# A change to a kernel

A Trainium2 kernel in raw Bass. Each change is traced through the code before it is run; then its result is given, and at the end why.

## The inputs

From the reference program:

~~~python
D_MODEL = 1024
BATCH = 1
SEQ = 2048
DEPTH = 1
MIX_WIDTH = D_MODEL
RWKV_WIDTH = MIX_WIDTH // 2
POOL_WIDTH = MIX_WIDTH - RWKV_WIDTH
HEAD_DIM = 64
RWKV_HEADS = RWKV_WIDTH // HEAD_DIM
DECAY_LORA = 64
AAA_LORA = 64
GATE_LORA = 128
POOL_WINDOWS = (2, 4, 8, 16)
POOL_GROUPS = len(POOL_WINDOWS)
POOL_GROUP_DIM = POOL_WIDTH // POOL_GROUPS
RWKV_COLS = 3 * RWKV_WIDTH + DECAY_LORA + AAA_LORA + GATE_LORA
IN_COLS = RWKV_COLS + POOL_WIDTH
RWKV_SPLITS = (RWKV_WIDTH, 2 * RWKV_WIDTH, 3 * RWKV_WIDTH,
               3 * RWKV_WIDTH + DECAY_LORA, 3 * RWKV_WIDTH + DECAY_LORA + AAA_LORA)
D_FF = 2816
CONV_WIDTH = 3
NORM_EPS = 1e-6
GN_EPS = 64e-5
kernel_name = 'hymba_rwkv7_pool_convffn'
_drawn_inputs = setup_inputs
def setup_inputs(seed: int = 0) -> dict:
    key = jax.random.key(seed)
    ks = jax.random.split(key, 24)
    n = lambda k, s: jax.random.normal(k, s, jnp.float32)
    L = DEPTH
    return {
        'x': n(ks[0], (BATCH, SEQ, D_MODEL)),
        'pre_mix_norm': 1.0 + 0.05 * n(ks[1], (L, D_MODEL)),
        'w_in': n(ks[2], (L, D_MODEL, IN_COLS)) * D_MODEL ** -0.5,
        'mu_shift': jax.random.uniform(ks[3], (L, RWKV_COLS), jnp.float32),
        'w0': -1.0 + 0.5 * n(ks[4], (L, RWKV_WIDTH)),
        'w_decay_up': n(ks[5], (L, DECAY_LORA, RWKV_WIDTH)) * 0.5 * DECAY_LORA ** -0.5,
        'a0': 0.1 * n(ks[6], (L, RWKV_WIDTH)),
        'w_aaa_up': n(ks[7], (L, AAA_LORA, RWKV_WIDTH)) * 0.5 * AAA_LORA ** -0.5,
        'w_gate_up': n(ks[8], (L, GATE_LORA, RWKV_WIDTH)) * GATE_LORA ** -0.5,
        'k_k': 0.85 + 0.05 * n(ks[9], (L, RWKV_WIDTH)),
        'k_a': 1.0 + 0.05 * n(ks[10], (L, RWKV_WIDTH)),
        'r_k': 0.1 * n(ks[11], (L, RWKV_HEADS, HEAD_DIM)),
        'ln_x_w': 1.0 + 0.05 * n(ks[12], (L, RWKV_WIDTH)),
        'ln_x_b': 0.01 * n(ks[13], (L, RWKV_WIDTH)),
        'w_pool': n(ks[14], (L, POOL_GROUPS, POOL_GROUP_DIM, POOL_GROUP_DIM)) * POOL_GROUP_DIM ** -0.5,
        'pool_scale': 1.0 + 0.05 * n(ks[15], (L, POOL_WIDTH)),
        'w_out': n(ks[16], (L, MIX_WIDTH, D_MODEL)) * MIX_WIDTH ** -0.5,
        'post_mix_norm': 1.0 + 0.05 * n(ks[17], (L, D_MODEL)),
        'pre_ffn_norm': 1.0 + 0.05 * n(ks[18], (L, D_MODEL)),
        'w_up': n(ks[19], (L, D_MODEL, 2 * D_FF)) * D_MODEL ** -0.5,
        'conv_w': n(ks[20], (L, CONV_WIDTH, 2 * D_FF)) * CONV_WIDTH ** -0.5,
        'conv_b': 0.01 * n(ks[21], (L, 2 * D_FF)),
        'w_down': n(ks[22], (L, D_FF, D_MODEL)) * D_FF ** -0.5,
        'post_ffn_norm': 1.0 + 0.05 * n(ks[23], (L, D_MODEL)),
    }
def setup_inputs(seed=0):
    import zlib
    import numpy as np
    out = dict(_drawn_inputs(seed))
    spreads = {}
    factors = {'k_k': 8.0, 'ln_x_b': 8.0, 'conv_b': 6.668}
    for name, (base, spread) in spreads.items():
        noise = np.random.default_rng([zlib.crc32(name.encode()), seed]).standard_normal(out[name].shape)
        drawn = base * np.exp(spread * noise) if base else spread * noise
        out[name] = jnp.asarray(drawn.astype(out[name].dtype))
    for name, factor in factors.items():
        out[name] = (out[name] * factor).astype(out[name].dtype)
    return out
~~~

## The kernel

This version passes the check below. Parts that the changes do not touch are left out, as marked.

~~~python
import math
from contextlib import ExitStack
import numpy as np
import concourse.bass as bass
from concourse import mybir
F32 = mybir.dt.float32
F32R = mybir.dt.float32r
ALU = mybir.AluOpType
ACT = mybir.ActivationFunctionType
AX = mybir.AxisListType
P = 128
D_MODEL, SEQ = 1024, 2048
RWKV_WIDTH, POOL_WIDTH, HEAD_DIM = 512, 512, 64
# ... lines 14 to 19 left out
TB = 512
BLOCKS = SEQ // TB
# ... lines 22 to 24 left out
PAIRS = RWKV_WIDTH // P
SHIFTED = 14
LORA, GATE, K0, R0, V0, POOL0 = 0, 1, 2, 6, 10, 14
HALO = 16
C = 32
SC = P
CH = SC // C
UNITS = PAIRS * CH
DBL = UNITS // 2
# ... lines 34 to 36 left out
CONSTS = {}
def _layout():
    at = 0
# ... lines 40 to 64 left out
def const_view(a, name):
    at, size, shape = CONSTS[name]
    v = a["consts"][:, at:at + size]
    return v.rearrange("p (a b) -> p a b", b=shape[1]) if len(shape) == 2 else v
class Steps:
    def __init__(self, eng, sem, base=0):
        self.eng, self.sem, self.base, self.n = eng, sem, base, 0
# ... lines 72 to 75 left out
    def wait(self, n=None):
# ... lines 77 to 80 left out
ONE = 1
# ... lines 82 to 91 left out
def phase_project(nc, a, scr):
    ctx, sems = ExitStack(), []
    with ctx:
        def sb(name, shape, dt=F32):
            return ctx.enter_context(nc.sbuf_tensor("p1_" + name, shape, dt))
        def sem(name):
            sems.append(nc.alloc_semaphore("p1_" + name))
            return sems[-1]
# ... lines 100 to 105 left out
        RING = 4
# ... lines 107 to 109 left out
        inv = sb("inv", [P, C, C])
        prod = sb("prod", [P, C * C // 4])
        above = sb("above", [P, C, C])
# ... lines 113 to 120 left out
        ident = sb("ident", [P, P])
# ... lines 122 to 144 left out
        s_const = sem("constants_built")
# ... lines 146 to 149 left out
        s_sq = sem("rms_root")
# ... lines 151 to 163 left out
        s_inv = sem("inverse_ready")
        s_ist = sem("inverse_stored")
# ... lines 166 to 172 left out
        s_gr = sem("gate_read")
# ... lines 174 to 205 left out
        s_ab = sem("ab_gram_done")
# ... lines 207 to 219 left out
        STEPS = C - 2
        PARTS = (0, 12, 20, STEPS)
        POOL_GROUP = (3, 2, 1, 0)
# ... lines 223 to 233 left out
        with nc.Block() as block:
# ... lines 235 to 251 left out
                def load_ab(k):
                    sp.wait_ge(s_abst, ONE + 16 * CH * (k + 1))
                    sp.wait_ge(s_ist, ONE + k * 16)
                    sp.dma_start(inv[:, :, :], scr["ab"][bass.ds(k, 1)].rearrange("b m s t -> (b m) s t")).then_inc(s_abl, 16)
                def store_inv(k):
                    sp.wait_ge(s_inv, ONE + k + 1)
                    sp.dma_start(scr["inv"][bass.ds(k, 1)].rearrange("b m s t -> (b m) s t"), inv[:, :, :]).then_inc(s_ist, 16)
# ... lines 259 to 529 left out
            def _(dve):
                POOL_STEPS = sum(g + 1 for g in range(PAIRS))
# ... lines 532 to 673 left out
            def _(pe):
# ... lines 675 to 693 left out
                def gram(b, r):
# ... lines 695 to 701 left out
                    for g in range(2):
                        tok = slice((2 * r + g) * P, (2 * r + g) * P + P)
# ... lines 704 to 708 left out
                    last.then_inc(s_ab, 1)
# ... lines 710 to 713 left out
                def small(b, pair):
# ... lines 715 to 735 left out
                    if pair == 5:
                        pe.wait_ge(s_gr, ONE + b + 1)
# ... lines 738 to 773 left out
                pe.wait_ge(s_const, ONE + 1)
# ... lines 775 to 797 left out
def phase_recur(nc, a, scr):
    ctx, sems = ExitStack(), []
    with ctx:
        def sb(name, shape, dt=F32):
            return ctx.enter_context(nc.sbuf_tensor("p2_" + name, shape, dt))
        def sem(name):
            sems.append(ctx.enter_context(nc.semaphore("p2_" + name)))
            return sems[-1]
        H = HEAD_DIM
        N = SEQ // SC
        BATCH = TB // SC
        STEPS = C - 2
        FIRST = BLOCKS - 2
        def two(name, shape):
            return [sb(f"{name}{i}", shape) for i in range(2)]
        ar = [sb(f"ar{i}", [P, 2, PAIRS, SC]) for i in range(BATCH)]
# ... lines 814 to 819 left out
        am = two("am", [P, UNITS, 2 * C])
        ark = [sb(f"ark{i}", [P, UNITS, 2 * C]) for i in range(BATCH)]
        bkt = two("bkt", [P, UNITS, P])
        uv = [sb(f"uv{i}", [P, CH, PAIRS, H]) for i in range(BATCH)]
        atm = [sb(f"atm{i}", [P, CH // 2, PAIRS, 2 * H]) for i in range(BATCH)]
        y = two("y", [P, DBL, H])
        inv = sb("inv", [P, C, C])
        prod = sb("prod", [P, C * C // 4])
        xt = [sb(f"xt{i}", [P, DBL, 2, C]) for i in range(BATCH)]
        z0 = sb("z0", [P, DBL, H])
        st = [[sb(f"st{p}{c}", [P, PAIRS, H]) for c in range(CH)] for p in range(2)]
        sumst = sb("sumst", [P, PAIRS, H])
        y2 = sb("y2", [P, DBL, H])
        stat = sb("stat", [P, 4, DBL])
        mo = sb("mo", [P, PAIRS, SC])
        geps = sb("geps", [P, 1])
        ident = sb("ident", [P, P])
        strict = sb("strict", [P, 2, C])
        causal = sb("causal", [P, 2, C])
        above = sb("above", [P, C, C])
        lnw = sb("lnw", [P, PAIRS])
        lnb = sb("lnb", [P, PAIRS])
        bank = ctx.enter_context(nc.psum_tensor("p2_bank", [P, 8, 512], F32))
        SB, YB, GB, ROT = 2, 3, 4, (6, 7)
        ubank = [bank[:, n, :].rearrange("p (c j v) -> p c j v", c=2, j=PAIRS) for n in range(2)]
# ... lines 845 to 854 stand in the diff
        s_inv = sem("inverse_ready")
        s_ist = sem("inverse_stored")
        s_xt = [sem(f"inverse_blocks{i}_loaded") for i in range(BATCH)]
        s_v = [sem(f"v_rows{i}_loaded") for i in range(2)]
        s_a = [sem(f"a_rows{i}_loaded") for i in range(2)]
        s_zero = sem("a_rows_zeroed")
        s_xz = sem("inverse_blocks_zeroed")
        s_full = [sem(f"turn_bank{b}_full") for b in ROT]
        s_read = [sem(f"turn_bank{b}_read") for b in ROT]
        s_z = sem("z_done")
# ... lines 865 to 869 left out
        s_yd = sem("y_done")
        s_yh = sem("y_upper_heads")
        s_yr = sem("y_read")
        s_gn = sem("norm_step")
        s_yc = sem("y_centred")
        s_yc2 = sem("y_normed")
        s_sq = sem("y_squared")
        s_var = sem("y_var")
        s_sd = sem("y_deviation")
        s_add = sem("bonus_added")
# ... lines 880 to 886 stand in the diff
        def vrows(e):
            return urows(1 - e)
        def quad(e, h):
            return slice(64 * e + 32 * h, 64 * e + 32 * h + 32)
        def half(h):
            return slice(H * h, H * h + H)
# ... lines 893 to 920 stand in the diff
            t, k = job(i, name)
            eng.wait_ge(s_read[t], ONE + k + 1)
        def wait_full(eng, i, name):
            t, k = job(i, name)
            eng.wait_ge(s_full[t], ONE + k + 1)
        credit(nc, sems)
        with nc.Block() as block:
            @block.sync
            def _(sp):
# ... lines 930 to 959 stand in the diff
                        tok = bass.ds(n * SC, SC)
                        sp.wait_ge(s_bk, ONE + n * 8)
                        for dst, key in ((bt, "bt"), (kt, "kt")):
# ... lines 963 to 970 stand in the diff
                                sp.dma_start(uv[far][quad(1 - e, h), :, :, :].rearrange("s (c e) j v -> s e c (j v)", e=2)[:, e], vrow[n, e, h]
                                             ).then_inc(s_v[p], 16)
                        if i == -2:
                            sp.wait_ge(s_zero, ONE + 1)
                        sp.wait_ge(s_a[p], ONE + n // 2 * 128)
                        for e in range(2):
                            for h in range(2):
                                for c2 in range(2):
                                    sp.dma_start(atm[far][quad(e, h), c2, :, half(h)], arow[n, e, h][:, c2].rearrange("s (j k) -> s j k", k=H)
# ... lines 980 to 997 stand in the diff
            def _(gp):
# ... lines 999 to 1017 stand in the diff
                                    off = 64 * kind + 32 * h2
                                    nc.gpsimd.tensor_copy(
# ... lines 1020 to 1031 stand in the diff
            def _(act):
# ... lines 1033 to 1039 stand in the diff
                        act.wait_ge(s_full[t], ONE + k + 1)
                        for out_ap, in_ap in copies:
                            last = nc.scalar.activation(out_ap, in_ap(bank[:, ROT[t], :]), ACT.Copy)
                        last.then_inc(s_read[t], 1)
                    def wide(n):
                        return lambda v: v.rearrange("p (u k) -> p u k", k=n)
                    def read_u(c4):
                        e = c4 % 2
                        act.wait_ge(s_p1, ONE + i * CH + c4 + 1)
                        nc.scalar.activation(uv[slot - 1][urows(e), c4, :, :], ubank[p][urows(e), c4 // 2, :, :], ACT.Copy).then_inc(s_u, 1)
                    def read_bk(n):
# ... lines 1051 to 1081 stand in the diff
                            last = nc.scalar.activation(mo[:, j, :], bank[:, ROT[t], j * SC:(j + 1) * SC], ACT.Identity,
# ... lines 1083 to 1093 stand in the diff
                LINKS = 2 * STEPS + 1
                def first_step(k):
                    dve.wait_ge(s_ab, ONE + (k - FIRST) * 16 + 32)
                    st = Steps(dve, s_step, (k - FIRST) * LINKS)
                    st.link(nc.vector.tensor_tensor(inv[:, :, :], inv[:, :, :], above[:, :, :], ALU.mult))
                def steps(k, lo, hi):
                    st = Steps(dve, s_step, (k - FIRST) * LINKS)
                    st.n = 1 + 2 * lo
                    for step in range(lo, hi):
                        s = STEPS - step
                        n, m = s, C - 1 - s
                        pv = prod[:, 0:n * m].rearrange("p (s t) -> p s t", t=m)
                        st.link(nc.vector.tensor_tensor(pv, inv[:, 0:n, s:s + 1].to_broadcast([P, n, m]),
                                                        inv[:, s:s + 1, s + 1:C].to_broadcast([P, n, m]), ALU.mult))
# ... lines 1108 to 1125 stand in the diff
                            return
                        if part == 0:
                            first_step(kb)
                        else:
                            lo, hi = ((part - 1) * STEPS // (PARTS - 1), part * STEPS // (PARTS - 1))
                            steps(kb, lo, hi)
                            if part == PARTS - 1:
                                last_step(kb)
                    def advance(c4):
                        n = i * CH + c4 + 1
                        dve.wait_ge(s_s, ONE + n)
                        update = bank[:, SB, 0:PAIRS * H].rearrange("p (j v) -> p j v", v=H)
                        if c4 % 2 == 0:
                            nc.vector.tensor_tensor(st[p][c4 + 1][:, :, :], update, st[p][c4][:, :, :], ALU.add).then_inc(s_sn, 1)
                            dve.wait_ge(s_sn, ONE + n)
                        else:
                            nc.vector.tensor_tensor(sumst[:, :, :], update, st[p][c4][:, :, :], ALU.add).then_inc(s_sum, 1)
                            at = i * 2 + c4 // 2
# ... lines 1144 to 1192 stand in the diff
            def _(pe):
# ... lines 1194 to 1202 stand in the diff
                        pe.wait_ge(s_read[t], ONE + k)
                        for n in range(count):
                            last = matmul(bank[:, ROT[t], :], n)
                        last.then_inc(s_full[t], 1)
                    def z():
                        for c2 in range(2):
                            for j in range(PAIRS):
                                for e in range(2):
                                    last = nc.tensor.matmul(ubank[q][urows(e), c2, j, :], xt[slot][urows(e), j * 2 + c2, :, :].rearrange("p h t -> p (h t)"),
                                                            z0[urows(e), j * 2 + c2, :], start=c2 + j == 0, stop=True, skip_group_check=True)
                        last.then_inc(s_z, 1)
                    def from_state(c4):
                        pe.wait_ge(s_sn, ONE + i * CH + c4)
                        for j in range(PAIRS):
                            last = nc.tensor.matmul(ubank[p][urows(c4 % 2), c4 // 2, j, :], w[p][:, j, c4, :], st[p][c4][:, j, :],
                                                    start=False, stop=True, skip_group_check=True)
                        last.then_inc(s_p1, 1)
                    def to_state(c4):
                        pe.wait_ge(s_u, ONE + i * CH + c4 + 1)
                        for j in range(PAIRS):
                            for h2 in range(2):
# ... lines 1224 to 1250 stand in the diff
                            for k in range(2):
                                last = nc.tensor.matmul(bank[64 * k:64 * k + 64, GB + j // 2, at:at + 2 * C], bk[p][:, j, u, 64 * k:64 * k + 64],
# ... lines 1253 to 1305 stand in the diff
                            t, k = job(i, f"w{e}")
                            pe.wait_ge(s_read[t], ONE + k)
                            banks.append(bank[:, ROT[t], :])
                        for d in range(DBL):
                            for e in range(2):
                                last = nc.tensor.matmul(banks[e][:, d * 2 * C:(d + 1) * 2 * C], atm[slot][urows(e), d % 2, d // 2, :],
                                                        xt[slot][urows(e), d, :, :], start=True, stop=True)
# ... lines 1313 to 1319 stand in the diff
                iterations(body)
def phase_mix_out(nc, a, scr):
    ctx, sems = ExitStack(), []
    with ctx:
        def sb(name, shape, dt=F32):
            return ctx.enter_context(nc.sbuf_tensor("p3_" + name, shape, dt))
        def two(name, shape, dt=F32):
            return [sb(f"{name}{i}", shape, dt) for i in range(2)]
        def sem(name):
            sems.append(ctx.enter_context(nc.semaphore("p3_" + name)))
            return sems[-1]
        N = SEQ // P
        HALF = D_MODEL // TB
# ... lines 1333 to 1350 left out
        ident = sb("ident", [P, P])
        bank = ctx.enter_context(nc.psum_tensor("p3_bank", [P, 8, 512], F32))
        s_par = sem("params_loaded")
        s_const = sem("eps_written")
# ... lines 1355 to 1363 left out
        s_sq = sem("squares_summed")
# ... lines 1365 to 1388 left out
        with nc.Block() as block:
            @block.sync
            def _(sp):
                for k in range(KT):
                    sp.dma_start(w_raw[:, k, :], a["w_out"][0, k * P:(k + 1) * P, :]).then_inc(s_w[k], 16)
                    if k < 2:
                        sp.dma_start(m_raw[k][:, :, :], scr["mix"][:, :, k * P:(k + 1) * P]).then_inc(s_m[k], 16)
                    if k == 0:
# ... lines 1397 to 1399 left out
                        sp.dma_start(ident[:, :], const_view(a, "ident")).then_inc(s_par, 16)
                def body(t, p):
                    if not isinstance(t, int) or t < N - 2:
                        sp.wait_ge(s_mh, ONE + t + 1)
                        sp.wait_ge(s_ml, ONE + t + 1)
                        sp.dma_start(m_raw[p][:, :, :], scr["mix"][:, :, bass.ds(t * P + 2 * P, P)]).then_inc(s_m[p], 16)
# ... lines 1406 to 1408 left out
                    sp.dma_start(x[p][:, :], xv[bass.ds(t, 1), :, :].rearrange("t p d -> p (t d)")).then_inc(s_x[p], 16)
                tiles(nc.sync, body)
                for p in range(2):
                    sp.wait_ge(s_sx[p], ONE + N * 8)
                    sp.wait_ge(s_sh[p], ONE + N * 8)
                    sp.wait_ge(s_sl[p], ONE + N * 8)
            @block.gpsimd
            def _(gp):
                nc.gpsimd.memset(eps[:, :], NORM_EPS).then_inc(s_const, 1)
                for k in range(KT):
                    if k % 2 == 0:
                        gp.wait_ge(s_wh, ONE + k + 1)
                        nc.gpsimd.tensor_tensor(w_lo[:, k, :], w_raw[:, k, :], w_hi[:, k, :].bitcast(F32), ALU.subtract).then_inc(s_wl, 1)
                    if k < 2:
                        gp.wait_ge(s_mh, ONE + k + 1)
                        nc.gpsimd.tensor_tensor(m_lo[k][:, :, :], m_raw[k][:, :, :], m_hi[k][:, :, :].bitcast(F32), ALU.subtract).then_inc(s_ml, 1)
                def low_h(t, p):
                    gp.wait_ge(s_hh, ONE + t + 1)
                    if later(t):
                        gp.wait_ge(s_sl[p], ONE + (t - p) * 8)
                    nc.gpsimd.tensor_tensor(h_lo[p][:, :, :], h[p][:, :, :], h_hi[p][:, :, :].bitcast(F32), ALU.subtract).then_inc(s_hl, 1)
                def body(t, p):
                    if not isinstance(t, int) or t < N - 2:
                        gp.wait_ge(s_mh, ONE + t + 3)
# ... lines 1433 to 1438 left out
            def _(act):
                def high_m(t, p):
# ... lines 1441 to 1443 left out
                    nc.scalar.activation(m_hi[p][:, :, :], m_raw[p][:, :, :], ACT.Copy).then_inc(s_mh, 1)
                def high_h(t, p):
# ... lines 1446 to 1448 left out
                    nc.scalar.activation(h_hi[p][:, :, :], h[p][:, :, :], ACT.Copy).then_inc(s_hh, 1)
                    act.wait_ge(s_hh, ONE + t + 1)
                    act.dma_start(scr["h_hi"][:, :, bass.ds(t * P, P)], h_hi[p][:, :, :].bitcast(F32)).then_inc(s_sh[p], 16)
                def store_low(t, p):
                    act.wait_ge(s_hl, ONE + t + 1)
                    act.dma_start(scr["h_lo"][:, :, bass.ds(t * P, P)], h_lo[p][:, :, :].bitcast(F32)).then_inc(s_sl[p], 16)
                for k in range(KT):
                    act.wait_ge(s_w[k], ONE + 16)
                    nc.scalar.activation(w_hi[:, k, :], w_raw[:, k, :], ACT.Copy).then_inc(s_wh, 1)
# ... lines 1458 to 1488 left out
            def _(dve):
# ... lines 1490 to 1493 left out
                def turn(t, p):
                    dve.wait_ge(s_tr, ONE + t + 1)
                    if later(t):
                        dve.wait_ge(s_hh, ONE + t - 1)
                        dve.wait_ge(s_hl, ONE + t - 1)
                    nc.vector.tensor_tensor(h[p][:, :, :], bank[:, 4 + 2 * p:6 + 2 * p, :].rearrange("p b (k t) -> p (b k) t", t=P),
                                            gain[:, :].unsqueeze(2).to_broadcast([P, KT, P]), ALU.mult).then_inc(s_h, 1)
# ... lines 1501 to 1516 left out
            def _(pe):
# ... lines 1518 to 1542 left out
def phase_ffn(nc, a, scr, out):
    ctx, sems = ExitStack(), []
    with ctx:
        def sb(name, shape, dt=F32):
            return ctx.enter_context(nc.sbuf_tensor("p4_" + name, shape, dt))
        def two(name, shape, dt=F32):
            return [sb(f"{name}{i}", shape, dt) for i in range(2)]
        def sem(name):
            sems.append(ctx.enter_context(nc.semaphore("p4_" + name)))
            return sems[-1]
        HALF = D_MODEL // TB
# ... lines 1554 to 1578 left out
        ident = acc[:, 1, 0:P]
        bank = ctx.enter_context(nc.psum_tensor("p4_bank", [P, 8, 512], F32))
        cw_bank = bank[:, 4, 0:TAPS * 2 * FF].rearrange("p (t s f) -> p s f t", s=2, f=FF)
        s_par = sem("params_loaded")
        s_const = sem("zeros_written")
# ... lines 1584 to 1593 left out
        s_sq = sem("squares_summed")
# ... lines 1595 to 1906 left out
    scr = {k: scratch(k, (P, PAIRS, SEQ)) for k in ("rt", "at", "bt", "kt", "bonus", "g")}
    for k in ("vT", "aT"):
        scr[k] = scratch(k, (SEQ, RWKV_WIDTH))
    for k in ("ab", "inv"):
        scr[k] = scratch(k, (BLOCKS, P, C, C))
# ... lines 1912 to 1932 left out
~~~

## The check

Each version is built for the chip and then run in the instruction-level simulator with its race detector on. The run must end, and the outputs must be finite and agree with the reference within bounds. A version can fail by a data race, a semaphore race, a deadlock, NaN or inf, wrong values, a read of memory that it has not written, or a refusal by the build. The simulator fills memory that was never written with NaN and refuses most reads of bytes that still belong to an earlier tile.

## Change 1, to the kernel above

~~~diff
--- before.py
+++ after.py
@@ -845,10 +845,12 @@
         ybank = bank[:, YB, :].rearrange("p (u v) -> p u v", v=H)
         s_par = sem("params_loaded")
         s_const = sem("zeros_written")
-        s_in = sem("inputs_loaded")
+        s_in = sem("b_k_loaded")
+        s_arl = [sem(f"a_r{i}_loaded") for i in range(2)]
         s_in2 = sem("bonus_gate_loaded")
         s_bk = sem("bk_built")
         s_gram = sem("gram_done")
+        s_am = sem("gram_strict_read")
         s_gr = sem("gram_read")
         s_ab = sem("ab_loaded")
         s_step = sem("inverse_step")
@@ -880,7 +882,7 @@
         s_mo = sem("mix_ready")
         s_mix = sem("mix_stored")
         s_go = sem("gpsimd_started")
-        TURN = {"z0": 0, "bk0": 1, "bk1": 0, "bk2": 1, "bk3": 0, "y": 1, "w0": 0, "w1": 1}
+        TURN = {"bk0": 0, "y": 1, "bk1": 0, "bk2": 1, "bk3": 0, "z0": 1, "w0": 0, "w1": 1}
         JOBS = list(TURN)
         def urows(e):
             return slice(64 * e, 64 * e + 64)
@@ -893,28 +895,26 @@
         def by_parity(v, e):
             return v.rearrange("p j (c e) n -> p j c e n", e=2)[:, :, :, e, :]
         def iterations(body):
-            for i in range(-2, N + 2):
+            for i in range(-2, N + 4):
                 body(i, i % 2, (i + 1) % BATCH)
-        def batch(i):
-            return (i + 1) // BATCH
         def solved(i, slot):
-            k = batch(i) + (1 if slot else 0)
-            return k if i >= 0 and 1 <= k < BLOCKS else None
+            k = (i + 1) // BATCH + (2 if slot else 1)
+            return k if i >= 0 and FIRST <= k < BLOCKS else None
         def stages(i):
-            return i + 2 < N, 0 <= i + 1 < N, 0 <= i < N, 0 <= i - 1 < N
+            return i + 2 < N, 0 <= i + 1 < N, 0 <= i < N, 0 <= i - 1 < N, 0 <= i - 2 < N, 0 <= i - 3 < N
         def turns(i):
             out = [0 for _ in ROT]
             for k in range(-2, i):
-                _, a2, _, c = stages(k)
+                _, a2, _, _, _, d = stages(k)
                 for name, t in TURN.items():
-                    if c if name[0] == "y" else a2:
+                    if d if name[0] == "y" else a2:
                         out[t] += 1
             return out
         def job(i, name):
-            _, a2, _, c = stages(i)
+            _, a2, _, _, _, d = stages(i)
             t, before = TURN[name], 0
             for other in JOBS[:JOBS.index(name)]:
-                if TURN[other] == t and (c if other[0] == "y" else a2):
+                if TURN[other] == t and (d if other[0] == "y" else a2):
                     before += 1
             return t, turns(i)[t] + before
         def wait_read(eng, i, name):
@@ -930,30 +930,24 @@
                 def load_ab(k):
                     sp.wait_ge(s_ist, ONE + (k - FIRST) * 16)
                     sp.dma_start(inv[:, :, :], scr["ab"][bass.ds(k, 1)].rearrange("b m s t -> (b m) s t")).then_inc(s_ab, 16)
-                def spread(k):
+                def store_inv(k):
+                    sp.wait_ge(s_inv, ONE + k - FIRST + 1)
+                    sp.dma_start(scr["inv"][bass.ds(k, 1)].rearrange("b m s t -> (b m) s t"), inv[:, :, :]).then_inc(s_ist, 16)
+                def spread(n):
+                    k, g = n // BATCH, n % BATCH
                     if k >= FIRST:
-                        sp.wait_ge(s_inv, ONE + k - FIRST + 1)
-                        sp.dma_start(scr["inv"][bass.ds(k, 1)].rearrange("b m s t -> (b m) s t"), inv[:, :, :]).then_inc(s_ist, 16)
                         sp.wait_ge(s_ist, ONE + (k - FIRST) * 16 + 16)
-                    elif k == 0:
-                        sp.wait_ge(s_xz, ONE + 1)
+                    if k:
+                        sp.wait_ge(s_z, ONE + n - BATCH + 1)
                     view = scr["inv"].rearrange("b (e g h d) s t -> g e h b s d t", e=2, g=BATCH, h=2)
-                    for g in range(BATCH):
-                        if k:
-                            sp.wait_ge(s_z, ONE + k * BATCH - BATCH + g + 1)
-                        for q in range(4):
-                            sp.dma_start(xt[g][C * q:C * q + C, :, q % 2, :], view[g, q // 2, q % 2][bass.ds(k, 1)].rearrange("b s d t -> (b s) d t")
-                                         ).then_inc(s_xt[g], 16)
-                    if FIRST <= k < BLOCKS - 1:
-                        load_ab(k + 1)
+                    for q in range(4):
+                        sp.dma_start(xt[g][C * q:C * q + C, :, q % 2, :], view[g, q // 2, q % 2][bass.ds(k, 1)].rearrange("b s d t -> (b s) d t")
+                                     ).then_inc(s_xt[g], 16)
                 vrow = scr["vT"].rearrange("(n c e s) (h x) -> n e h s c x", c=2, e=2, s=C, h=2)
                 arow = scr["aT"].rearrange("(n c e s) (h x) -> n e h s c x", c=2, e=2, s=C, h=2)
                 def body(i, p, slot):
-                    a1, a2, b, c = stages(i)
+                    a1, a2, b, o, c, d = stages(i)
                     k = solved(i, slot)
-                    if i == -2:
-                        load_ab(FIRST)
-                        sp.dma_start(above[:, :, :], const_view(a, "above")).then_inc(s_ab, 16)
                     if a1:
                         n = i + 2
                         far = (slot + 1) % BATCH
@@ -963,8 +957,9 @@
                             sp.dma_start(dst[:, :, :], scr[key][:, :, tok]).then_inc(s_in, 16)
                         if i > 1:
                             sp.wait_ge(s_yd, ONE + i - 1)
+                        sp.wait_ge(s_arl[p], ONE + n // 2 * 32)
                         for m, key in enumerate(("at", "rt")):
-                            sp.dma_start(ar[far][:, m, :, :], scr[key][:, :, tok]).then_inc(s_in, 16)
+                            sp.dma_start(ar[far][:, m, :, :], scr[key][:, :, tok]).then_inc(s_arl[p], 16)
                         sp.wait_ge(s_v[p], ONE + n // 2 * 64)
                         for e in range(2):
                             for h in range(2):
@@ -980,18 +975,26 @@
                                                  ).then_inc(s_a[p], 16)
                     if i == -2:
                         with nc.allow_non_contiguous_dma(reason="per-feature parameters, once"):
-                            for dst, key in ((ident[:, :], "ident"), (strict[:, :, :], "strict"), (causal[:, :, :], "causal")):
+                            for dst, key in ((strict[:, :, :], "strict"), (causal[:, :, :], "causal"), (ident[:, :], "ident")):
                                 sp.dma_start(dst, const_view(a, key)).then_inc(s_par, 16)
                             for dst, name in ((lnw, "ln_x_w"), (lnb, "ln_x_b")):
                                 sp.dma_start(dst[:, :], a[name][0].rearrange("(t p) -> p t", p=P)).then_inc(s_par, 16)
-                        spread(0)
-                    if c:
-                        tok = bass.ds((i - 1) * SC, SC)
-                        sp.wait_ge(s_mo, ONE + i - 1)
+                        sp.wait_ge(s_xz, ONE + 1)
+                        for n in range(BATCH):
+                            spread(n)
+                        load_ab(FIRST)
+                        sp.dma_start(above[:, :, :], const_view(a, "above")).then_inc(s_ab, 16)
+                    if 0 <= i < N - BATCH:
+                        spread(i + BATCH)
+                    if d:
+                        tok = bass.ds((i - 3) * SC, SC)
+                        sp.wait_ge(s_mo, ONE + i - 3)
                         for dst, key in ((bonus[:, :, :], "bonus"), (gate[:, :, :], "g")):
                             sp.dma_start(dst, scr[key][:, :, tok]).then_inc(s_in2, 16)
                     if k is not None and slot == 0:
-                        spread(k)
+                        store_inv(k)
+                        if k + 1 < BLOCKS:
+                            load_ab(k + 1)
                 iterations(body)
                 sp.wait_ge(s_mix, ONE + 16 * N)
             @block.gpsimd
@@ -999,19 +1002,16 @@
                 for i in range(2):
                     nc.gpsimd.memset(bk[i][:], 0.0)
                 nc.gpsimd.memset(geps[:, :], GN_EPS).then_inc(s_const, 1)
-                for i in range(BATCH):
-                    last = nc.gpsimd.memset(atm[i][:], 0.0)
-                last.then_inc(s_zero, 1)
-                gp.wait_ge(s_zero, ONE + 1)
+                gp.wait_ge(s_const, ONE + 1)
                 def body(i, p, slot):
-                    a1, a2, b, c = stages(i)
+                    a1, a2, b, o, c, d = stages(i)
                     if a1:
                         n = i + 2
-                        gp.wait_ge(s_in, ONE + n * 64 + 64)
+                        gp.wait_ge(s_in, ONE + n * 32 + 32)
                         if b:
                             wait_full(gp, i - 1, "bk3")
-                        if i > 1:
-                            gp.wait_ge(s_mo, ONE + i - 1)
+                        if i > 3:
+                            gp.wait_ge(s_mo, ONE + i - 3)
                         for e in range(2):
                             for kind, src in ((e, bt), (1 - e, kt)):
                                 for h2 in range(2):
@@ -1020,12 +1020,12 @@
                                         by_parity(bk[p][64 * h2:64 * h2 + 64, :, :, off:off + C], e),
                                         by_parity(src[64 * h2:64 * h2 + 64, :, :].rearrange("p j (c t) -> p j c t", t=C), e)
                                     ).then_inc(s_bk, 1)
-                    if c:
+                    if d:
                         gp.wait_ge(s_bk, ONE + 8 * min(i + 3, N))
-                        gp.wait_ge(s_in2, ONE + i * 32)
+                        gp.wait_ge(s_in2, ONE + (i - 2) * 32)
                         wait_read(gp, i, "y")
                         nc.gpsimd.tensor_tensor(mo[:, :, :], mo[:, :, :], bonus[:, :, :], ALU.add).then_inc(s_add, 1)
-                        gp.wait_ge(s_add, ONE + i)
+                        gp.wait_ge(s_add, ONE + i - 2)
                         nc.gpsimd.tensor_tensor(mo[:, :, :], mo[:, :, :], gate[:, :, :], ALU.mult).then_inc(s_mo, 1)
                 iterations(body)
             @block.scalar
@@ -1033,7 +1033,7 @@
                 act.wait_ge(s_const, ONE + 1)
                 act.wait_ge(s_par, ONE + 80)
                 def body(i, p, slot):
-                    a1, a2, b, c = stages(i)
+                    a1, a2, b, o, c, d = stages(i)
                     q = 1 - p
                     def read(name, *copies):
                         t, k = job(i, name)
@@ -1051,31 +1051,15 @@
                         read(f"bk{n}", (bkt[q][:, 4 * n:4 * n + 4, :], wide(P)))
                     if b:
                         read_u(0)
-                    if 0 <= i - 2 < N:
-                        act.wait_ge(s_mo, ONE + i - 1)
-                        act.dma_start(scr["mix"][:, 0:PAIRS, bass.ds((i - 2) * SC, SC)], mo[:, :, :]).then_inc(s_mix, 16)
+                    if 0 <= i - 4 < N:
+                        act.wait_ge(s_mo, ONE + i - 3)
+                        act.dma_start(scr["mix"][:, 0:PAIRS, bass.ds((i - 4) * SC, SC)], mo[:, :, :]).then_inc(s_mix, 16)
                     if a2:
-                        read("z0", (z0[:, :, :], wide(H)))
                         read_bk(0)
                     if b:
                         read_u(1)
-                    if a2:
-                        read_bk(1)
-                        read_bk(2)
-                    if c:
-                        act.wait_ge(s_yc, ONE + i)
-                        nc.scalar.activation(y2[:, :, :], y[q][:, :, :], ACT.Square).then_inc(s_sq, 1)
-                    if b:
-                        read_u(2)
-                    if a2:
-                        read_bk(3)
-                    if c:
-                        act.wait_ge(s_var, ONE + i)
-                        nc.scalar.activation(stat[:, 2, :], stat[:, 1, :], ACT.Sqrt, scale=1.0 / H, bias=geps[:, 0:1]).then_inc(s_sd, 1)
-                    if b:
-                        read_u(3)
-                    if c:
-                        act.wait_ge(s_mix, ONE + (i - 1) * 16)
+                    if d:
+                        act.wait_ge(s_mix, ONE + (i - 3) * 16)
                         t, k = job(i, "y")
                         act.wait_ge(s_full[t], ONE + k + 1)
                         for j in range(PAIRS):
@@ -1083,11 +1067,28 @@
                                                         scale=lnw[:, j:j + 1], bias=lnb[:, j:j + 1])
                         last.then_inc(s_read[t], 1)
                     if a2:
+                        read_bk(1)
+                    if b:
+                        read_u(2)
+                    if a2:
+                        read_bk(2)
+                    if c:
+                        act.wait_ge(s_yc, ONE + i - 1)
+                        nc.scalar.activation(y2[:, :, :], y[p][:, :, :], ACT.Square).then_inc(s_sq, 1)
+                    if a2:
+                        read_bk(3)
+                        read("z0", (z0[:, :, :], wide(H)))
+                    if b:
+                        read_u(3)
+                    if c:
+                        act.wait_ge(s_var, ONE + i - 1)
+                        nc.scalar.activation(stat[:, 2, :], stat[:, 1, :], ACT.Sqrt, scale=1.0 / H, bias=geps[:, 0:1]).then_inc(s_sd, 1)
+                    if o:
+                        act.wait_ge(s_yd, ONE + i)
+                        nc.scalar.activation(y[q][:, :, :], ybank, ACT.Copy).then_inc(s_yr, 1)
+                    if a2:
                         for e in range(2):
                             read(f"w{e}", (by_parity(w[q], e), lambda v: v.rearrange("p (j c t) -> p j c t", j=PAIRS, t=2 * C)))
-                    if b:
-                        act.wait_ge(s_yd, ONE + i + 1)
-                        nc.scalar.activation(y[p][:, :, :], ybank, ACT.Copy).then_inc(s_yr, 1)
                 iterations(body)
             @block.vector
             def _(dve):
@@ -1108,18 +1109,20 @@
                         st.link(nc.vector.tensor_tensor(inv[:, 0:n, s + 1:C], inv[:, 0:n, s + 1:C], pv, ALU.add))
                 def last_step(k):
                     nc.vector.memset(inv[:, :, :].rearrange("p s t -> p (s t)")[:, 0:C * C:C + 1], 1.0).then_inc(s_inv, 1)
-                for t in (*xt, st[0][0]):
+                for t in (*atm, *xt, st[0][0]):
                     last = nc.vector.memset(t[:], 0.0)
+                    if t is atm[BATCH - 1]:
+                        last.then_inc(s_zero, 1)
                 last.then_inc(s_xz, 1)
                 dve.wait_ge(s_par, ONE + 80)
                 dve.wait_ge(s_const, ONE + 1)
                 GAPS = 8
                 PARTS = GAPS * (BATCH - 1) + 3
                 def body(i, p, slot):
-                    a1, a2, b, c = stages(i)
+                    a1, a2, b, o, c, d = stages(i)
                     kb = solved(i, slot)
                     q = 1 - p
-                    yv = y[q][:, :, :]
+                    yv = y[p][:, :, :]
                     def gap(n):
                         part = GAPS * ((slot - 1) % BATCH) + n
                         if kb is None or kb < FIRST or part >= PARTS:
@@ -1144,49 +1147,52 @@
                             dve.wait_ge(s_sum, ONE + at + 1)
                             nc.vector.tensor_tensor((st[p][2] if c4 == 1 else st[q][0])[:, :, :], sumst[:, :, :],
                                                     scr["pend"][:, :, at:at + 1].to_broadcast([P, PAIRS, H]), ALU.mult).then_inc(s_sn, 1)
+                    def masks(dst, mask, at, done):
+                        dve.wait_ge(s_gram, ONE + i + 2)
+                        g2 = bank[:, GB:GB + 2, :].rearrange("p b (u n) -> p (b u) n", n=2 * C)
+                        nc.vector.tensor_tensor(dst[:, :, :].rearrange("p u (h t) -> p u h t", t=C),
+                                                g2[:, :, at:at + C].unsqueeze(2).to_broadcast([P, UNITS, 2, C]),
+                                                mask[:, :, :].unsqueeze(1).to_broadcast([P, UNITS, 2, C]), ALU.mult).then_inc(done, 1)
+                    g = (i - 2) * 3
                     if b:
                         dve.wait_ge(s_sn, ONE + i * CH)
-                    if c:
-                        g = (i - 1) * 3
-                        dve.wait_ge(s_yr, ONE + i)
-                        nc.vector.tensor_reduce(stat[:, 0, :], yv, AX.X, ALU.add).then_inc(s_gn, 1)
-                        dve.wait_ge(s_gn, ONE + g + 1)
+                    if a2:
+                        masks(am[q], strict, 0, s_am)
                     gap(0)
                     if b:
                         advance(0)
-                    if c:
-                        nc.vector.tensor_scalar(stat[:, 0, :], stat[:, 0, :], -1.0 / H, None, ALU.mult).then_inc(s_gn, 1)
-                        dve.wait_ge(s_gn, ONE + g + 2)
-                        nc.vector.tensor_tensor(yv, yv, stat[:, 0, :].unsqueeze(2).to_broadcast([P, DBL, H]), ALU.add).then_inc(s_yc, 1)
+                    if a2:
+                        masks(ark[slot], causal, C, s_gr)
                     gap(1)
                     if b:
                         advance(1)
                         dve.wait_ge(s_sn, ONE + i * CH + 2)
+                    if c:
+                        dve.wait_ge(s_yr, ONE + i - 1)
+                        nc.vector.tensor_reduce(stat[:, 0, :], yv, AX.X, ALU.add).then_inc(s_gn, 1)
+                        dve.wait_ge(s_gn, ONE + g + 1)
+                        nc.vector.tensor_scalar(stat[:, 0, :], stat[:, 0, :], -1.0 / H, None, ALU.mult).then_inc(s_gn, 1)
+                        dve.wait_ge(s_gn, ONE + g + 2)
+                        nc.vector.tensor_tensor(yv, yv, stat[:, 0, :].unsqueeze(2).to_broadcast([P, DBL, H]), ALU.add).then_inc(s_yc, 1)
                     gap(2)
-                    if c:
-                        dve.wait_ge(s_sq, ONE + i)
-                        nc.vector.tensor_reduce(stat[:, 1, :], y2[:, :, :], AX.X, ALU.add).then_inc(s_var, 1)
                     gap(3)
                     if b:
                         advance(2)
                     gap(4)
                     if c:
-                        dve.wait_ge(s_sd, ONE + i)
+                        dve.wait_ge(s_sq, ONE + i - 1)
+                        nc.vector.tensor_reduce(stat[:, 1, :], y2[:, :, :], AX.X, ALU.add).then_inc(s_var, 1)
+                    gap(5)
+                    if b:
+                        if o:
+                            dve.wait_ge(s_yd, ONE + i)
+                        advance(3)
+                    gap(6)
+                    if c:
+                        dve.wait_ge(s_sd, ONE + i - 1)
                         nc.vector.reciprocal(stat[:, 3, :], stat[:, 2, :]).then_inc(s_gn, 1)
                         dve.wait_ge(s_gn, ONE + g + 3)
                         nc.vector.tensor_tensor(yv, yv, stat[:, 3, :].unsqueeze(2).to_broadcast([P, DBL, H]), ALU.mult).then_inc(s_yc2, 1)
-                    gap(5)
-                    if b:
-                        advance(3)
-                    gap(6)
-                    if a1:
-                        dve.wait_ge(s_gram, ONE + i + 3)
-                        g2 = bank[:, GB:GB + 2, :].rearrange("p b (u n) -> p (b u) n", n=2 * C)
-                        for dst, mask, at in ((am[p], strict, 0), (ark[(slot + 1) % BATCH], causal, C)):
-                            last = nc.vector.tensor_tensor(dst[:, :, :].rearrange("p u (h t) -> p u h t", t=C),
-                                                           g2[:, :, at:at + C].unsqueeze(2).to_broadcast([P, UNITS, 2, C]),
-                                                           mask[:, :, :].unsqueeze(1).to_broadcast([P, UNITS, 2, C]), ALU.mult)
-                        last.then_inc(s_gr, 1)
                     gap(7)
                 iterations(body)
             @block.tensor
@@ -1194,9 +1200,9 @@
                 pe.wait_ge(s_const, ONE + 1)
                 pe.wait_ge(s_par, ONE + 80)
                 def body(i, p, slot):
-                    a1, a2, b, c = stages(i)
+                    a1, a2, b, o, c, d = stages(i)
                     q = 1 - p
-                    cur, far = ar[slot - 1], ar[(slot + 1) % BATCH]
+                    old, far = ar[slot - 2], ar[(slot + 1) % BATCH]
                     now, nxt = uv[slot - 1], uv[slot]
                     def turn(name, matmul, count):
                         t, k = job(i, name)
@@ -1224,27 +1230,28 @@
                                 last = nc.tensor.matmul(bank[half(h2), SB, j * H:(j + 1) * H], bkt[p][:, j * CH + c4, half(h2)], now[:, c4, j, :],
                                                         start=True, stop=True)
                         last.then_inc(s_s, 1)
-                    def outputs():
-                        pe.wait_ge(s_yr, ONE + i)
-                        def from_r(h2, first):
-                            for j in range(PAIRS):
-                                for c4 in range(CH):
-                                    last = nc.tensor.matmul(ybank[C * c4:C * c4 + C, j * 2 + h2, :], cur[half(h2), 1, j, c4 * C:c4 * C + C],
-                                                            st[p][c4][half(h2), j, :], start=first and j == 0, stop=True, skip_group_check=True)
-                            return last
-                        from_r(0, True).then_inc(s_yh, 1)
+                    def from_r(h2):
+                        if h2 == 0:
+                            pe.wait_ge(s_yr, ONE + i - 1)
+                        else:
+                            pe.wait_ge(s_yh, ONE + i)
+                        for j in range(PAIRS):
+                            for c4 in range(CH):
+                                last = nc.tensor.matmul(ybank[C * c4:C * c4 + C, j * 2 + h2, :], old[half(h2), 1, j, c4 * C:c4 * C + C],
+                                                        st[q][c4][half(h2), j, :], start=h2 + j == 0, stop=True, skip_group_check=True)
+                        last.then_inc(s_yd if h2 else s_yh, 1)
+                    def from_uv():
                         for j in range(PAIRS):
                             for h2 in range(2):
                                 for c4 in range(CH):
-                                    nc.tensor.matmul(ybank[C * c4:C * c4 + C, j * 2 + h2, :], ark[slot - 1][:, j * CH + c4, h2 * C:h2 * C + C],
-                                                     now[:, c4, j, :], start=False, stop=True, skip_group_check=True)
-                        pe.wait_ge(s_yh, ONE + i + 1)
-                        from_r(1, False).then_inc(s_yd, 1)
+                                    nc.tensor.matmul(ybank[C * c4:C * c4 + C, j * 2 + h2, :], ark[slot - 2][:, j * CH + c4, h2 * C:h2 * C + C],
+                                                     uv[slot - 2][:, c4, j, :], start=False, stop=True, skip_group_check=True)
                     def bk_transposes(n):
                         turn(f"bk{n}", lambda o, u: nc.tensor.transpose(o[:, u * P:(u + 1) * P], bk[q][:, n, u, :], ident[:, :]), 4)
                     def grams(j):
                         if j == 0:
                             pe.wait_ge(s_bk, ONE + i * 8 + 24)
+                            pe.wait_ge(s_arl[p], ONE + (i + 2) // 2 * 32 + 32)
                             pe.wait_ge(s_gr, ONE + i + 2)
                         for u in range(CH):
                             at = (j % 2 * CH + u) * 2 * C
@@ -1253,53 +1260,18 @@
                                                         far[:, :, j, u * C:(u + 1) * C], start=True, stop=True)
                         if j == PAIRS - 1:
                             last.then_inc(s_gram, 1)
-                    if b:
-                        wait_read(pe, i - 1, "w1")
-                        from_state(0)
-                    if a2:
+                    def z0_products():
                         pe.wait_ge(s_v[q], ONE + (i + 1) // 2 * 64 + 64)
-                        pe.wait_ge(s_gr, ONE + i + 2)
-                        def z0_step(o, d):
+                        pe.wait_ge(s_am, ONE + i + 2)
+                        def step(o, d):
                             j, c2 = d // 2, d % 2
                             for e in range(2):
                                 last = nc.tensor.matmul(o[urows(e), d * H:(d + 1) * H], am[q][vrows(e), j * CH + 2 * c2 + e, :],
                                                         nxt[vrows(e), 2 * c2 + e, j, :], start=True, stop=True)
                             return last
-                        turn("z0", z0_step, DBL)
-                    if b:
-                        to_state(0)
-                    if a2:
-                        bk_transposes(0)
-                        bk_transposes(1)
-                    if b:
-                        from_state(1)
-                    if a2:
-                        bk_transposes(2)
-                    if b:
-                        to_state(1)
-                    if a2:
-                        bk_transposes(3)
-                    if b:
-                        from_state(2)
-                    if a1:
-                        grams(0)
-                    if b:
-                        to_state(2)
-                    if a1:
-                        grams(1)
-                        grams(2)
-                    if b:
-                        from_state(3)
-                    if a1:
-                        grams(3)
-                    if c:
-                        pe.wait_ge(s_yc2, ONE + i)
-                        turn("y", lambda o, j: nc.tensor.transpose(o[:, j * SC:(j + 1) * SC], y[q][:, 2 * j:2 * j + 2, :].rearrange("p h v -> p (h v)"),
-                                                                   ident[:, :]), PAIRS)
-                    if b:
-                        to_state(3)
-                    if a2:
-                        pe.wait_ge(s_xt[slot], ONE + batch(i) * 64 + 64)
+                        turn("z0", step, DBL)
+                    def w_products():
+                        pe.wait_ge(s_xt[slot], ONE + (i + 1) // BATCH * 64 + 64)
                         pe.wait_ge(s_a[q], ONE + (i + 1) // 2 * 128 + 128)
                         banks = []
                         for e in range(2):
@@ -1313,7 +1285,49 @@
                                 if d == DBL - 1:
                                     last.then_inc(s_full[TURN[f"w{e}"]], 1)
                     if b:
-                        outputs()
+                        wait_read(pe, i - 1, "w1")
+                        from_state(0)
+                    if a2:
+                        bk_transposes(0)
+                    if b:
+                        to_state(0)
+                    if o:
+                        from_r(0)
+                    if d:
+                        pe.wait_ge(s_yc2, ONE + i - 2)
+                        turn("y", lambda o, j: nc.tensor.transpose(o[:, j * SC:(j + 1) * SC], y[q][:, 2 * j:2 * j + 2, :].rearrange("p h v -> p (h v)"),
+                                                                   ident[:, :]), PAIRS)
+                    if b:
+                        from_state(1)
+                    if a2:
+                        bk_transposes(1)
+                    if b:
+                        to_state(1)
+                    if o:
+                        from_uv()
+                    if a2:
+                        bk_transposes(2)
+                    if b:
+                        from_state(2)
+                    if a2:
+                        bk_transposes(3)
+                    if b:
+                        to_state(2)
+                    if o:
+                        from_r(1)
+                    if a2:
+                        z0_products()
+                    if b:
+                        from_state(3)
+                    if a1:
+                        grams(0)
+                    if b:
+                        to_state(3)
+                    if a2:
+                        w_products()
+                    if a1:
+                        for j in range(1, PAIRS):
+                            grams(j)
                     if a2:
                         wait_read(pe, i, "z0")
                         z()
~~~

### Trace

**Step 1. Hunks in order.**
- Semaphores: `s_in` now counts only bt/kt. New are `s_arl[2]` and `s_am`.
- `TURN` is reordered to bk0, y, bk1, bk2, bk3, z0, w0, w1.
- `iterations` runs to N+3. `solved` and `stages` (now a1, a2, b, o, c, d), `turns` and `job` change. `batch` goes.
- SP: `spread` works per unit, `store_inv` is split out, `ar` loads count on `s_arl[p]`, and bonus/gate move to d.
- GpSimd: the atm memsets leave, and the counts shift for mo, bonus and gate.
- ScalarE: read order changes. `y2`, `stat`, `y`, `mo` and the mix store shift by one or two iterations.
- VectorE: it zeroes `atm`. The masks move to a2, on `am[q]` and `ark[slot]`. Norm steps use `y[p]`, and there is a `s_yd` wait before `advance(3)`.
- TensorE: `outputs` becomes `from_r`/`from_uv` one iteration later on `ar[slot - 2]`, `ark[slot - 2]`, `uv[slot - 2]` and `st[q]`. The schedule is rewritten.

**Step 2. Which unit sits where?** N=16, BATCH=4, BLOCKS=4, FIRST=2, i=-2..19. a1 handles unit i+2, a2 i+1, b i, o i-1, c i-2, d i-3. `slot` is (i+1)%4, so a2 is slot, b slot-1, o slot-2, far slot+1. At i=5: far=3 (unit 7), slot=2 (unit 6), slot-1=1 (unit 5), slot-2=0 (unit 4). All four differ. The last d is i=18 and the last mix store i=19, so `16 * N` is reachable.

**Step 3. Rotating banks.** Bank 6 takes bk0, bk1, bk3, w0; bank 7 takes y, bk2, z0, w1. TensorE issues bk0, y, bk1, bk2, bk3, z0, w0/w1, and ScalarE reads in that order. `turns` and `job` both gate y by d. The first y is i=3 and the last i=18, where a2 is false and y is alone. Counts agree on both sides.

**Step 4. Can `ar` be overwritten before the late `from_r`?** At i the load targets unit i+2, over unit i-2, read by `from_r` at i-1. SP waits `s_yd, ONE + i - 1`; units 0..i-2 give exactly i-1. First reuse is i=2, waiting for 1. The same wait precedes the uv loads, and `from_uv` precedes `from_r(1)` on TensorE, whose matmuls complete in program order per the Trainium skill's TensorE page. `s_arl[p]` holds n//2*32 before the load, and grams wait for `(i + 2) // 2 * 32 + 32`. At i=-2: 32, two DMAs. At i=13: unit 15, 7*32+32=256, eight units of odd parity. No partial count can meet it, since the earlier pair is awaited first. `s_in` at n=0 is 32, at n=15 512, each pair held behind `s_bk`.

**Step 5. Do the state tiles survive until `from_r` reads `st[q]`?** At i, `advance(3)` writes `st[q][0]`, which `from_r` of unit i-1 reads. `dve.wait_ge(s_yd, ONE + i)` precedes it; unit i-1 raises the count to i. `st[p][1..3]` were last read at i-1, and VectorE waited for that one iteration earlier. At i=0 o is false and `st[1][0]` has no reader yet. At i=16, `from_r` reads `st[1]`, while `advance(3)` at 15 wrote `st[0][0]`.

**Step 6. Gram masks.** At i unit i+1's grams, made at i-1, have count i+2, matching `s_gram, ONE + i + 2`. Grams at i wait `s_gr, ONE + i + 2`, raised by the ark mask at i, after the am mask. At i=-2 that is zero. `am[q]` was last read at i-2 and `ark[slot]` (unit i-3) by `from_uv` at i-2, both earlier on TensorE than the awaited grams. Who orders unit 15's ark? It is masked at i=14, and the last `s_gr` wait is i=13, covering unit 14 only. But `advance(1)` at i=14 follows the mask on the FIFO VectorE, and `from_state(2)` at i=14 waits `s_sn` 58. `from_uv` at 16 is therefore behind the mask's completion.

**Step 7. y and norm.** `from_r(0)` waits `s_yr` i-1, the copy of unit i-2. The copy into `y[q]` at i follows ScalarE's y read for unit i-3, which needed the y transposes full. VectorE at c waits `s_yr` i-1 for unit i-2. `s_gn` is g+1, g+2, g+3 with g=(i-2)*3: at i=2 1..3, at i=17 46..48. The final multiply on `y[p]` comes after `s_sd`, which depends on `s_var`, on `s_sq` and so on the Square read. y transposes wait `s_yc2` i-2, unit i-3.

**Step 8. ybank accumulation.** `start=h2 + j == 0` clears the bits once per quadrant c4. The h2=1 columns are first written by `from_uv`, bits clear, hence overwritten; `from_r(1)` then adds. The two 64-row tiles are kept apart by `pe.wait_ge(s_yh, ONE + i)`, which the PSUM page of the Trainium skill calls for. Interleaved work uses banks 0, 1, 2, 6, 7, so nothing clears bank 3.

**Step 9. mo.** The ScalarE write at d waits `s_mix` (i-3)*16, units up to i-4, whose store was issued earlier in that iteration after `s_mo` i-3. GpSimd waits `s_in2` (i-2)*32 and `s_add` i-2, both matching unit i-3. bonus/gate reload after `s_mo` i-3.

**Step 10. Inverse schedule.** `solved` gives k=2 for i=0..3, k=3 for i=4..7, else None. Parts 0..26 end at i=3, gap 2. SP stores at i=3, then `load_ab(3)` waits `s_ist` 16. `spread(8)` at i=4 waits 16 and `spread(12)` at i=8 waits 32, after the i=7 store. `spread(4)` waits `s_z` 1, from z at i=-1. `first_step` needs 32, then 48. w_products for unit 8 need `s_xt[0]` 192: three spreads. Blocks 0 and 1 come from phase one, whose relevant lines are left out.

**Step 11. Zeroing.** VectorE clears `atm` first and raises `s_zero` on the fourth tile; SP waits before the arow loads. `xt` and `st[0][0]` are under `s_xz`, awaited before `spread(0)`. GpSimd's memsets of bk and geps are fenced by `s_const`. None of these waits needs SP first.

**Step 12. Other reused tiles.** `bk[p]` is rewritten after bk3 of i-1 is full, behind both readers. bkt is rewritten only after a bk transpose that follows `to_state(3)` of i-1; w0 and w1 are read before `from_state(0)` through `wait_read(pe, i - 1, "w1")`. ubank[q] is rewritten by z after the z0 read, which follows unit i-1's `read_u(3)`.

**Step 13. Deadlock, middle trip i=5?** PE reaches y needing `s_yc2` 3, done by VectorE at i=4. ScalarE's Square needs `s_yc`, issued after `advance(1)`, needing u1, already read. VectorE's `s_sq` wait comes after `advance(2)`, so `from_state(3)` is free. Its `s_yd` wait needs `from_r(1)`, ahead of z0. `s_s` for `advance(3)` needs u3, which ScalarE reads before its `s_var` wait. `s_sd` follows `s_var`. grams(0) needs `s_gr`, raised early, and bk from GpSimd, whose bk3 wait is for i-1. At i=3 SP's `store_inv` stalls on VectorE gap 2, after all loads for i=3 are issued. No cycle forms.

**Step 14. Weighing.** No fault was found. The riskiest new access is `advance(3)` writing `st[q][0]` beside the delayed `from_r`, closed by `dve.wait_ge(s_yd, ONE + i)`; next is unit 15's ark, closed through `s_sn`. A few helper lines are unseen. The forecast is a pass.

Verdict before the run: it passes the check (chance of passing: 86 in 100).

### Result

The version passed the check. It also gave the right result on a Trainium2 chip.

## Why change 1 passed

A near version failed with a semaphore race:

~~~text
SemaphoreRace: SP (I-5329) increments semaphore 103:p2_a_r_loaded from 65 to 81 and is not ordered after PE (I-7445)'s wait for it >= 65, which can be met by SP (I-5310) (incremented it to 49), SP (I-5311) (incremented it to 65) and also by SP (I-5311) (incremented it to 65) and this update: on hardware the wait may pass after either.
~~~

From that version to this one:

~~~diff
--- before.py
+++ after.py
@@ -847,5 +847,5 @@
         s_const = sem("zeros_written")
         s_in = sem("b_k_loaded")
-        s_arl = sem("a_r_loaded")
+        s_arl = [sem(f"a_r{i}_loaded") for i in range(2)]
         s_in2 = sem("bonus_gate_loaded")
         s_bk = sem("bk_built")
@@ -958,6 +958,7 @@
                         if i > 1:
                             sp.wait_ge(s_yd, ONE + i - 1)
+                        sp.wait_ge(s_arl[p], ONE + n // 2 * 32)
                         for m, key in enumerate(("at", "rt")):
-                            sp.dma_start(ar[far][:, m, :, :], scr[key][:, :, tok]).then_inc(s_arl, 16)
+                            sp.dma_start(ar[far][:, m, :, :], scr[key][:, :, tok]).then_inc(s_arl[p], 16)
                         sp.wait_ge(s_v[p], ONE + n // 2 * 64)
                         for e in range(2):
@@ -1251,5 +1252,5 @@
                         if j == 0:
                             pe.wait_ge(s_bk, ONE + i * 8 + 24)
-                            pe.wait_ge(s_arl, ONE + i * 32 + 96)
+                            pe.wait_ge(s_arl[p], ONE + (i + 2) // 2 * 32 + 32)
                             pe.wait_ge(s_gr, ONE + i + 2)
                         for u in range(CH):
~~~

The easiest place to break was the `ar` load count. SP prefetches unit i+2 while PE may still wait for an earlier unit. For units 2 and 3 the `s_yd` wait does not apply (`if i > 1`), and `s_bk` tracks bt/kt, not `ar`. From unit 4 on `s_yd` does not close the gap either: its count `i - 1` comes from `from_r(1)` in PE's iteration i-1, ahead of that iteration's `grams(0)`, where PE waits for unit i+1.

The near version counted every pair on one `s_arl`. At i=-1 PE waits for ONE + 64 = 65; unit 0's two loads bring the count to 33, and unit 1's bring it to 49 and 65. SP's next increment, 65 to 81, is the fifth of 16 on this semaphore and so the first of unit 2, issued at i=0. Nothing placed it after those four completions or after PE's wait, so it could stand in for a missing one. The message says exactly this. The DMA page says the same of the chip: transfers in flight on one semaphore can fill each other's count.

Here `sp.wait_ge(s_arl[p], ONE + n // 2 * 32)` holds a pair back until every earlier pair of its parity is complete. For n=2 it needs 33, which is also PE's threshold for unit 0, so unit 2 cannot help meet that wait. The parity split keeps unit 1's increments off unit 0's semaphore while both pairs are in flight. The split without the added wait is not run.

The trace in hindsight. The forecast was right. Step 4 decided it: "No partial count can meet it, since the earlier pair is awaited first". Recounted, PE's threshold without ONE is 32 for unit 0 and 256 for unit 15, and SP first waits for 0 and 224, so only the unit's own two DMAs fill the last 32. The trace did not stress that neither `s_yd` nor `s_bk` places SP's next `ar` load after PE's wait for the unit before it, which is one of the two orders, either of them enough, that the near version lacked, as reported at unit 2.

Step 10 left blocks 0 and 1 to unprinted phase-one lines, and step 14 noted that a few helper lines are unseen. The pass, on the simulator and on the chip, bears these out for this run.

To carry over. When DMA loads are prefetched ahead of a consumer's semaphore wait, check that each new load on that semaphore is ordered after that wait or after the full count that the wait needs, as when the issuer awaits the full earlier count, and that loads allowed in flight together use different semaphores unless the same wait counts them all. Do not count on a reuse wait such as `s_yd` for this: it is not yet active on the first trips, and later it is met by work that comes before the consumer's newest wait.
